# A change to a kernel

A Trainium2 kernel in raw Bass. Each change is traced through the code before it is run; then its result is given, and at the end why.

## The inputs

From the reference program:

~~~python
D_MODEL = 1024
BATCH = 1
SEQ = 512
DEPTH = 2
DEC_BATCH = 1
DEC_SEQ = 32
PAST_LEN = 512
CHUNK = 64
EPS = 1e-6
N_AB = (DEPTH + 1) // 2
N_C = DEPTH // 2
H_A = D_MODEL // 256
DK_A = 128
DV_A = 128
CONV_W = 4
A_QK = H_A * DK_A
A_V = H_A * DV_A
CONV_DIM = 2 * A_QK + A_V
H_B = D_MODEL // 256
HD_B = 128
B_W = H_B * HD_B
FOX_QBLK = 128
HQ_C = D_MODEL // 64
HKV_C = HQ_C // 4
G_C = HQ_C // HKV_C
HD_C = 64
WINDOW = 128
NB_C = WINDOW // CHUNK
H_X = 4
HD_X = 128
MEM_LEN = 256
D_FF = 4 * D_MODEL
AB_IN = CONV_DIM + A_V + 2 * H_A + 3 * B_W + H_B
AB_MIX = A_V + B_W
C_IN = (HQ_C + 2 * HKV_C) * HD_C
C_MIX = HQ_C * HD_C
kernel_name = 'hybrid_stream_gdn_fox_swa_step'
~~~

The reference program's inputs, by name, type and shape:

~~~text
x_prompt: float32 [1, 512, 1024]
mem_prompt: float32 [1, 256, 1024]
x_sample: float32 [1, 32, 1024]
state_gdn: float32 [1, 1, 4, 128, 128]
state_gdn_conv: float32 [1, 1, 3, 1536]
cache_fox_k: float32 [1, 1, 512, 4, 128]
cache_fox_v: float32 [1, 1, 512, 4, 128]
cache_fox_logf: float32 [1, 1, 512, 4]
cache_swa_k: float32 [1, 1, 128, 4, 64]
cache_swa_v: float32 [1, 1, 128, 4, 64]
cache_mem_k: float32 [2, 1, 256, 4, 128]
cache_mem_v: float32 [2, 1, 256, 4, 128]
g_mix: float32 [2, 1024]
w_in_ab: float32 [1, 1024, 3596]
conv_w_a: float32 [1, 4, 1536]
a_log_a: float32 [1, 4]
dt_bias_a: float32 [1, 4]
onorm_g_a: float32 [1, 128]
f_bias_b: float32 [1, 4]
w_out_ab: float32 [1, 1024, 1024]
w_in_c: float32 [1, 1024, 1536]
sinks_c: float32 [1, 16]
w_out_c: float32 [1, 1024, 1024]
g_mem: float32 [2, 1024]
w_xkv: float32 [2, 1024, 1024]
g_cross: float32 [2, 1024]
w_xq: float32 [2, 1024, 512]
w_xo: float32 [2, 512, 1024]
g_mlp: float32 [2, 1024]
w_up: float32 [2, 1024, 4096]
w_down: float32 [2, 4096, 1024]
g_final: float32 [1024]
~~~

## The kernel

This version passes the check below. Parts that the changes do not touch are left out, as marked.

~~~python
import concourse.bass as bass
from concourse import mybir
from contextlib import ExitStack
def build_program(nc, t):
    f32, f32r = mybir.dt.float32, mybir.dt.float32r
    ALU, ACT, AX = mybir.AluOpType, mybir.ActivationFunctionType, mybir.AxisListType
    D = t["x_prompt"].shape[2]
    NPT = t["x_prompt"].shape[1]
    NS = t["x_sample"].shape[1]
    N = NPT + NS
    HALF = N // 2
    KT = D // 128
    H = t["state_gdn"].shape[2]
# ... lines 14 to 16 left out
    PAD = CW - 1
# ... lines 18 to 24 left out
    TT = NPT // 128
    NTOK = TT + 1
    EPS = 1e-6
    BIG = 1e30
    TOK = [(j, 128 * j, 128) for j in range(TT)] + [(TT, NPT, NS)]
    UPAD = PAD + NPT + PAD + NS
    GATES = 3 * H
    LIN = {}
# ... lines 33 to 41 left out
        LIN[name] = (p, q, panels, tpp)
        DRAINED[name] = d
        p, q, d = p + panels, q + panels * tpp, d + panels * tpp // (2 if name[:3] == "mlp" else 1)
    PANELS = p
    def last_tile(name):
        return DRAINED[name] + LIN[name][2] * LIN[name][3]
    PER_LAYER = (2 + NB) * KT
    NORM_BASE = [0, KT, 2 * KT, PER_LAYER, PER_LAYER + KT, PER_LAYER + 2 * KT, 2 * PER_LAYER]
# ... lines 50 to 56 stand in the diff
    with ctx:
        def sem(name):
            return ctx.enter_context(nc.semaphore(name))
        cursor = [(nc.sbuf_base + 31) // 32 * 32]
        def place(name, shape, dt=f32, at=None):
            size = 4
            for n in shape[1:]:
                size *= n
            size = (size + 31) // 32 * 32
            if at is None:
                at = cursor[0]
                cursor[0] += size
            return nc.alloc_sbuf_tensor_at(name, shape, dt, offset=at)
        x = place("x", [128, KT, N])
        xh_at = cursor[0]
        xh = place("xh", [128, KT, N], f32r)
        xl_at = cursor[0]
# ... lines 74 to 84 left out
        ident = place("ident", [128, 128])
        ones = place("ones", [128, 128])
        upper = place("upper", [128, NPT])
        chunk_upper = place("chunk_upper", [128, 128])
        chunk_later = place("chunk_later", [128, 128])
        chunk_mask = place("chunk_mask", [128, 128])
# ... lines 91 to 96 stand in the diff
        NROW = 9 * KT + CW * NCONV + 1
        cols = place("cols", [128, NROW])
# ... lines 99 to 126 left out
        (ua, z, vb_f, kb_f, qb_f, vb_n, nF, PT0) = arena(
            ("ua", [128, NCONV, UPAD]), ("z", [128, H, N]),
            ("vb_f", [128, H, N]), ("kb_f", [128, H, N]), ("qb_f", [128, H, N]),
            ("vb_n", [128, NTOK, H * HD]), ("nF", [128, H, N]),
            ("PT0", [128, 2, 5 * 128]))
# ... lines 132 to 146 left out
        gates_start = peak[0] + 4 * 2 * N
# ... lines 148 to 157 left out
        more, end = region(gates_start)
        gates_raw = more("gates_raw", [128, NTOK, GATES])
        gate_tmp = more("gate_tmp", [128, NTOK, GATES])
        gates = more("gates", [128, NTOK, GATES])
# ... lines 162 to 176 stand in the diff
        mh, ml = mem_buf("mh", [128, KT, MEM], f32r), mem_buf("ml", [128, KT, MEM], f32r)
        kx_rows, vx_rows = mem_buf("kx_rows", [128, 2, H * HD]), mem_buf("vx_rows", [128, 2, H * HD])
# ... lines 179 to 193 left out
        LP = ctx.enter_context(nc.psum_tensor("LP", [128, 4, 512], f32))
        MP = ctx.enter_context(nc.psum_tensor("MP", [128, 4, 512], f32))
# ... lines 196 to 213 left out
        stored = sem("stored")
        relu_ready, hh_ready, hsq_ready, h_ready = (sem("relu_ready"), sem("hh_ready"), sem("hsq_ready"),
                                                    sem("h_ready"))
        gate_pe, gate_act, gate_dve = sem("gate_pe"), sem("gate_act"), sem("gate_dve")
        conv_act, conv_dve = sem("conv_act"), sem("conv_dve")
        turn_pe, turn_act = sem("turn_pe"), sem("turn_act")
        sc_ready, nm_ready, ex_ready, rr_ready = sem("sc_ready"), sem("nm_ready"), sem("ex_ready"), sem("rr_ready")
# ... lines 221 to 229 stand in the diff
        swa_loaded, swa_turned, swa_copied = sem("swa_loaded"), sem("swa_turned"), sem("swa_copied")
        y_scaled, y_turned, y_left, y_right, y_stored = (sem("y_scaled"), sem("y_turned"), sem("y_left"),
                                                         sem("y_right"), sem("y_stored"))
        arena_free = sem("arena_free")
        rows_pe, rows_act = sem("rows_pe"), sem("rows_act")
        head_sq, head_sum, head_ln, head_exp, head_mul = (sem("head_sq"), sem("head_sum"), sem("head_ln"),
# ... lines 236 to 239 left out
        s_zero, low_done = sem("s_zero"), sem("low_done")
# ... lines 241 to 244 left out
        def probs_of(u, columns):
            U = UNITS[u]
# ... lines 247 to 252 left out
        def fox_units(sample):
            out = []
            for h in range(H):
                hd = slice(h * HD, (h + 1) * HD)
                for j, a, P in (TOK[TT:] if sample else TOK[:TT]):
# ... lines 258 to 264 left out
                    out.append(unit(kind="fox", h=h, P=P, q=[qb_f[:, h, a:a + P]], keys=[keys], scale=HD ** -0.5,
                                    PT=PT0, v=v, D=HD, hi=xh[o], lo=xl[o]))
            return out
        def cross_units():
            out = []
            for h in range(0, H, 2):
                for j, a, P in TOK:
                    kT = kvT if j < TT else kxT
# ... lines 273 to 276 left out
                    out.append(unit(kind="cross", h=h, P=P, q=[q_x[:, g, a:a + P] for g in (h, h + 1)],
                                    keys=[[(kT[:, g, :], MEM)] for g in (h, h + 1)], scale=HD ** -0.5,
                                    PT=PTX, v=vv, D=HD, hi=xh[o], lo=xl[o]))
# ... lines 280 to 307 left out
        group("cross1", cross_units())
        def out_bank(U, u):
# ... lines 310 to 340 stand in the diff
        IN_B = (2, 3, 4, 5, 0, 1)
        def loads_of(name):
            l = int(name[-1]) if name[-1].isdigit() else 0
            if name in ("in_a", "in_b", "in_c", "mem0", "mem1", "xq0", "xq1", "out0", "out1"):
# ... lines 345 to 353 left out
        def _(sp):
# ... lines 355 to 449 left out
        def _(pool):
            n = [0]
            def step(inst):
                inst.then_inc(mask_done, 1)
                n[0] += 1
                pool.wait_ge(mask_done, n[0])
            def low_parts(s, need):
                pool.wait_ge(w_hi, need)
                pool.tensor_tensor(wl[s][:, :], stage[s][:, :], wh[s][:, :].bitcast(f32), ALU.subtract
                                   ).then_inc(w_lo, 1)
            def select(m, pattern, base, mult, op, fill):
                step(pool.affine_select(out=m, in_=m, pattern=pattern, base=base, channel_multiplier=mult,
                                        compare_op=op, fill=fill))
# ... lines 463 to 486 left out
            for n_, s in enumerate(LEVELS):
                part = level[:, n_, :].rearrange("p (b r c) -> p b r c", r=2, c=s)[:, :, 1, :]
                step(pool.memset(part, 1.0))
            for n_, s in enumerate(LEVELS):
                part = level[:, n_, :].rearrange("p (b r c) -> p b r c", r=2, c=s)[:, :, 1, :]
# ... lines 492 to 494 left out
            step(pool.iota(dist_s[:, :], [[-1, WIN + NS]], base=WIN, channel_multiplier=1,
                           allow_small_or_imprecise_dtypes=True))
            for n_, s in enumerate(LEVELS):
                part = level[:, n_, :].rearrange("p (b r c) -> p b r c", r=2, c=s)[:, :, 1, :]
# ... lines 499 to 506 stand in the diff
        def _(pe):
            TOKENS = ((0, HALF), (HALF, N))
            def block(slot, s, col, k, first, last, kt, halves, X):
                for n_, (w, part) in enumerate(((wh, 0), (wh, 1), (wl, 0))):
# ... lines 511 to 544 left out
            def one_pair(name, i, X, ready=None, kt=KT, halves=TOKENS, after_first=None, order=None,
                         between=None):
                p0, _, _, tpp = LIN[name]
# ... lines 548 to 731 left out
            pe.wait_ge(ol_ready, GROUP["fox_s"][0] + GROUP["fox_s"][1])
# ... lines 733 to 849 stand in the diff
                    for f in range(2 * H, 3 * H):
# ... lines 851 to 953 left out
        def _(act):
            n = [0]
            def step(inst):
                inst.then_inc(act_step, 1)
                n[0] += 1
            def settled():
                act.wait_ge(act_step, n[0])
            def store(dst, src):
                act.dma_start(dst, src).then_inc(stored, 16)
                STORES[0] += 1
# ... lines 964 to 1147 left out
            def head_rstd(f, scale):
# ... lines 1149 to 1151 left out
                act.activation(buf[:, :].rearrange("p (a n) -> p a n", a=2),
                               MP[:, 2 * (f % 2):2 * (f % 2) + 2, 0:HALF], ACT.Ln, bias=eps_col[:, :], scale=scale
                               ).then_inc(head_ln, 1)
                act.wait_ge(head_ln, f + 1)
                act.activation(buf[:, :], buf[:, :], ACT.Exp, scale=-0.5).then_inc(head_exp, 1)
# ... lines 1157 to 1214 stand in the diff
            for h in range(H + 2):
                if h < H:
                    head_square(2 * H + h, o_a[:, h, :])
# ... lines 1218 to 1344 left out
        def _(dve):
            n = [0]
            def step(inst):
                inst.then_inc(dve_step, 1)
                n[0] += 1
                return n[0]
            def after(count):
                dve.wait_ge(dve_step, count)
# ... lines 1353 to 1394 left out
                        dve.tensor_scalar(nm[0:P, u % 3, :], nm[0:P, u % 3, :], U["scale"], None, ALU.mult
                                          ).then_inc(nm_ready, 1)
# ... lines 1397 to 1532 left out
            for f in range(NCONV):
# ... lines 1534 to 1539 left out
                for i in range(CW):
                    if i == 0:
                        dve.tensor_scalar(b, ua[:, f, 0:NPT], conv_w(0, f), None, ALU.mult)
                        inst = dve.tensor_scalar(e, ua[:, f, PAD + NPT:PAD + NPT + NS], conv_w(0, f), None, ALU.mult)
                    else:
# ... lines 1545 to 1547 left out
                        inst = dve.scalar_tensor_tensor(out=e, in0=ua[:, f, PAD + NPT + i:PAD + NPT + i + NS],
# ... lines 1549 to 1557 left out
            attention("fox_p", delta_scales)
# ... lines 1559 to 1644 stand in the diff
                    dve.wait_ge(head_exp, f + 1)
                    dve.scalar_tensor_tensor(out=o_a[:, h, :], in0=o_a[:, h, :], scalar=column(ONORM),
# ... lines 1647 to 1649 left out
                    dve.tensor_tensor(o_a[:, h, :], o_a[:, h, :], z[:, h, :], ALU.mult).then_inc(head_y, 1)
# ... lines 1651 to 1654 left out
            def layer_end(l):
                for T in range(KT):
# ... lines 1657 to 1659 left out
                    if T == 2:
                        dve.wait_ge(mem_act, (KT + 1) * l + 1)
                        for c in range(MEM // 128):
                            inst = dve.tensor_scalar(m_rows[:, c, :], m_rows[:, c, :], mem_rs[:, c:c + 1], None,
# ... lines 1664 to 1770 left out
    _, np_, d = s["x_prompt"]
    ns = s["x_sample"][1]
    _, _, h, dk, dv = s["state_gdn"]
    cw, cdim = s["state_gdn_conv"][2:]
    win, hkv, hdc = s["cache_swa_k"][2:]
    depth, _, mem, hx, hdx = s["cache_mem_k"]
# ... lines 1777 to 1789 left out
~~~

## The check

Each version is built for the chip and then run in the instruction-level simulator with its race detector on. The run must end, and the outputs must be finite and agree with the reference within bounds. A version can fail by a data race, a semaphore race, a deadlock, NaN or inf, wrong values, a read of memory that it has not written, or a refusal by the build. The simulator fills memory that was never written with NaN and refuses most reads of bytes that still belong to an earlier tile.

## Change 1, to the kernel above

~~~diff
--- before.py
+++ after.py
@@ -50,7 +50,7 @@
     LATE_FIRST = [4, 5, 6, 7, 0, 1, 2, 3]
     RES = {"out0": 1, "xo0": 2, "out1": 4, "xo1": 5}
     FIRST_MASKS = 4
-    MASKS = 15 + 6 + 3 + 6 + 6 + 2 + 6 + 2
+    MASKS = 15 + 6 + 3 + 6 + 6 + 2 + 6 + 2 + 1 + 3
     GATE_LOGF = 6
     STORES_TOTAL = 2 + 2 * NTOK + 2 + 2 + 4 + 4
     ctx = ExitStack()
@@ -91,6 +91,7 @@
         chunk_rows = place("chunk_rows", [128, 2, 128])
         LEVELS = [1, 2, 4, 8, 16, 32]
         level = place("level", [128, len(LEVELS), 128])
+        chunk_ident = place("chunk_ident", [128, 64])
         diag_mask = place("diag_mask", [128, 128])
         dist_p = place("dist_p", [128, 256])
         dist_s = place("dist_s", [NS, WIN + NS])
@@ -162,15 +163,28 @@
         lf_past = more("lf_past", [128, PAST // 128, H])
         peak[0] = max(peak[0], end[0])
         delta_buf, delta_end = region(delta_at)
-        o_a = delta_buf("o_a", [128, H, N])
-        LT, Tm, TmT, Xm, BT, kn, vbt, kbe, vnew = [
-            delta_buf(n, [128, H, 128]) for n in ("LT", "Tm", "TmT", "Xm", "BT", "kn", "vbt", "kbe", "vnew")]
+        LT, Tm, TmT, Xm = [[delta_buf(f"{n}{c}", [128, H, 64 if c < 2 else NS]) for c in range(3)]
+                           for n in ("LT", "Tm", "TmT", "Xm")]
+        BT = [delta_buf(f"BT{c}", [128, 2, H, 64 if c < 2 else NS]) for c in range(3)]
         dec = Xm
-        AT, um, wT, qe, kd = [delta_buf(n, [128, 2, H, 128]) for n in ("AT", "um", "wT", "qe", "kd")]
-        S = delta_buf("S", [128, 3, H, 128])
-        gsm = delta_buf("gsm", [128, 2, 16])
-        eg = delta_buf("eg", [128, 2, 2, H])
-        assert delta_end[0] <= gates_start
+        AT = [delta_buf(f"AT{j}", [128, H, 64 if j < TT else NS]) for j in range(NTOK)]
+        kd = [place(f"kd{j}", [128, H, 128], at=xh_at + 4 * H * 128 * j) for j in range(TT)] + [
+            delta_buf("kd_s", [128, H, 128])]
+        vbt = [place(f"vbt{j}", [128, H, 128], at=xl_at + 4 * H * 128 * j) for j in range(TT)] + [
+            delta_buf("vbt_s", [128, H, 128])]
+        um = [place(f"um{j}", [128, H, 128], at=xl_at + 4 * H * 128 * j) for j in range(TT)] + [
+            delta_buf("um_s", [128, H, 128])]
+        assert 4 * H * 128 * TT <= 4 * H * N
+        at = delta_end[0]
+        kbe = [delta_buf(f"kbe{j}", [128, H, 128]) for j in range(NTOK)]
+        wT = [place(f"wT{j}", [128, H, 128 if j < TT else NS], at=at + 4 * H * 128 * j) for j in range(NTOK)]
+        grow = delta_buf("grow", [128, 2, H, 128])
+        vnew = delta_buf("vnew", [128, H, 128])
+        S = delta_buf("S", [128, 4, H, 128])
+        gsm = delta_buf("gsm", [128, NTOK, 16])
+        eg = delta_buf("eg", [128, NTOK, 2, H])
+        o_a = ua[:, 2 * H:3 * H, 0:N]
+        assert delta_end[0] <= gates_start, (delta_end[0], gates_start)
         mem_buf, mem_end = region(delta_at + 4 * H * N)
         m_rows = mem_buf("m_rows", [128, 2, D])
         m_squares = place("m_squares", [128, D], at=mem_end[0])
@@ -221,9 +235,11 @@
         p_ready, second_ready, sink_ready = sem("p_ready"), sem("second_ready"), sem("sink_ready")
         tr_ready, pt_ready, o_ready, oh_ready, ol_ready = (sem("tr_ready"), sem("pt_ready"), sem("o_ready"),
                                                            sem("oh_ready"), sem("ol_ready"))
-        inv_pe, inv_act, inv_dve = [[sem(f"inv_{e}{half}") for half in range(2)] for e in ("pe", "act", "dve")]
+        inv_pe, inv_act, inv_dve, inv_pool = [[sem(f"inv_{e}{c}") for c in range(3)]
+                                              for e in ("pe", "act", "dve", "pool")]
         rec_pe, rec_act, rec_dve = sem("rec_pe"), sem("rec_act"), sem("rec_dve")
-        row_pe, row_act, row_dve = sem("row_pe"), sem("row_act"), sem("row_dve")
+        sum_pe, sum_act, sum_dve = sem("sum_pe"), sem("sum_act"), sem("sum_dve")
+        turn_done, turn_used, grow_used = sem("turn_done"), sem("turn_used"), sem("grow_used")
         s_loaded = sem("s_loaded")
         mem_loaded, mem_act, mem_dve, mem_pe = sem("mem_loaded"), sem("mem_act"), sem("mem_dve"), sem("mem_pe")
         cross_loaded, cross_turned, cross_copied = sem("cross_loaded"), sem("cross_turned"), sem("cross_copied")
@@ -310,31 +326,53 @@
             bank = MP[0:U["D"], 2 + u % 2, 0:U["P"] * U["G"]]
             return bank.rearrange("p (g n) -> p g n", g=U["G"]) if U["G"] > 1 else bank
         SIZES = LEVELS[1:]
-        INV = {"pe": ["gram", "turns"] + [f"{w}{s}" for s in SIZES for w in ("x", "delta")] + ["uw"],
-               "act": ["gram", "turns"] + [f"x{s}" for s in SIZES] + ["uw"],
-               "dve": ["gram", "lower1", "turns"] + [w for s in SIZES[:-1] for w in (f"lower{s}", f"delta{s}")] + [
-                   f"delta{SIZES[-1]}"]}
-        REC = {"pe": ["ws0", "ds0", "o0", "ws1", "ds1", "o1"], "dve": ["ws0", "ds0", "ws1", "ds1"]}
-        def count_of(steps, name, j):
-            return j * len(steps) + steps.index(name) + 1
-        def delta_order(j):
-            main = []
-            if j < NTOK:
-                main = [("rows",), (0, "gram"), (1, "gram"), (0, "turns"), (1, "turns"), (0, "x2"), (0, "delta2"),
-                        (1, "x2")]
-                for s in SIZES[1:]:
-                    main += [(0, f"x{s}"), (1, f"delta{s // 2}"), (0, f"delta{s}"), (1, f"x{s}")]
-                main += [(1, f"delta{SIZES[-1]}"), (0, "uw"), (1, "uw")]
-            rec = []
-            if j:
-                nch = 2 if TOK[j - 1][2] == 128 else 1
-                rec = [("rec", f"{w}{c}") for c in range(nch) for w in ("ws", "ds", "o")]
+        STREAM = {0: 0, 1: 1, 2: 0, 3: 1, TT: 2}
+        ROUND = {0: 0, 1: 0, 2: 1, 3: 1, TT: 0}
+        WIDTH = {j: 64 if P == 128 else P for j, a, P in TOK}
+        assert TT == 4 and NS <= 32
+        def sizes_of(j):
+            return [n for n in SIZES if 2 * n <= WIDTH[j]]
+        def steps_of(j):
+            sizes = sizes_of(j)
+            pe = ["gram", "turns"]
+            dve = ["lower", "gram"]
+            for n in sizes:
+                pe += [f"x{n}"] + ([f"dt{n}"] if n != sizes[-1] else []) + [f"dtt{n}"]
+                dve += ([f"dt{n}"] if n != sizes[-1] else []) + [f"dtt{n}"]
+            return pe + ["uw"], ["gram", "turns"] + [f"x{n}" for n in sizes] + ["uw"], dve
+        INV_PE, INV_ACT, INV_DVE = zip(*[steps_of(j) for j in (0, 1, TT)])
+        def count_of(steps, name, r):
+            return r * len(steps) + steps.index(name) + 1
+        CHUNKS = [(TT, 0)] + [(j, c) for j in range(TT) for c in range(2)]
+        TURNS = [(kind, j) for kind in ("k", "v", "g") for j in (0, 1, TT)] + [
+            (kind, j) for kind in ("g", "k", "v") for j in (2, 3)]
+        GROWS = [j for kind, j in TURNS if kind == "g"]
+        OUTS = [TT] + list(range(TT))
+        def delta_order():
             out = []
-            for i in range(max(len(main), 1)):
-                out += main[i:i + 1]
-                if i >= 3 and (i - 3) % 4 == 0 or not main:
-                    out, rec = out + rec[:1], rec[1:]
-            return out + rec
+            turns = [("turn",) + t for t in TURNS]
+            recs = [("rec", name, j, c) for j, c in CHUNKS for name in ("ws", "ds", "o")]
+            for r, tiles in enumerate(((0, 1, TT), (2, 3))):
+                names = ["gram", "turns"] + [f"{w}{n}" for n in SIZES for w in ("x", "d")] + ["uw"]
+                later = [x for x in recs if r and x[2] in (0, 1, TT)]
+                for i, name in enumerate(names):
+                    for j in tiles:
+                        n = int(name[1:]) if name[0] in "xd" else 0
+                        if n and n not in sizes_of(j):
+                            continue
+                        out.append(("inv", name, j))
+                        if later and i:
+                            out.append(later.pop(0))
+                    if i < len(names) - 2 and turns and ROUND[turns[0][2]] == r:
+                        out.append(turns.pop(0))
+                out += later
+            return out + [x for x in recs if x[2] in (2, 3)]
+        DELTA = delta_order()
+        assert sum(x[0] == "turn" for x in DELTA) == len(TURNS)
+        def inv_bank(j, k):
+            return LP[:, 2 * STREAM[j] + k, :] if j < TT else MP[:, 2 + k, :]
+        def chunks_of(j):
+            return [slice(c * WIDTH[j], (c + 1) * WIDTH[j]) for c in range(2 if j < TT else 1)]
         MEM_PARTS = {4: (0, 1), 5: (2, 3, 4), 6: (5, 6, 7)}
         STORES = [0]
         block = ctx.enter_context(nc.Block())
@@ -499,8 +537,28 @@
                 select(part, [[2 * s, 64 // s], [0, s]], s - 1, -1, ALU.is_ge, 0.0)
             step(pool.memset(dist_p[0:64, 192:256], BIG))
             step(pool.memset(dist_p[64:128, 0:64], BIG))
+            step(pool.tensor_copy(level[64:128, :, 0:64], level[64:128, :, 64:128]))
+            step(pool.memset(chunk_ident[:, :], 0.0))
+            for c in range(2):
+                select(chunk_ident[:, :], [[-1, 64]], -64 * c, 1, ALU.not_equal, 1.0)
             assert n[0] == MASKS, n[0]
-            with pool.Fori(2, PANELS // 2) as i:
+            with pool.Fori(2, LIN["out0"][0] // 2 + 1) as i:
+                for s in range(2):
+                    low_parts(s, 2 * i + s + 1)
+            def level_mask(j, k):
+                s, r, P, C = STREAM[j], ROUND[j], TOK[j][2], WIDTH[j]
+                pool.wait_ge(inv_dve[s], count_of(INV_DVE[s], "lower", r))
+                if k >= 2:
+                    pool.wait_ge(inv_pe[s], count_of(INV_PE[s], f"x{SIZES[k - 2]}", r))
+                lower = level[0:P, k + 1, 0:C].rearrange("p (o n) -> p o n", o=1).to_broadcast([P, H, C])
+                pool.tensor_tensor(BT[s][0:P, k % 2, :, 0:C], LT[s][0:P, :, 0:C], lower, ALU.mult
+                                   ).then_inc(inv_pool[s], 1)
+            for what in DELTA:
+                if what[0] == "inv" and what[1] == "gram":
+                    level_mask(what[2], 0)
+                elif what[0] == "inv" and what[1][0] == "x" and int(what[1][1:]) < sizes_of(what[2])[-1]:
+                    level_mask(what[2], SIZES.index(int(what[1][1:])) + 1)
+            with pool.Fori(LIN["out0"][0] // 2 + 1, PANELS // 2) as i:
                 for s in range(2):
                     low_parts(s, 2 * i + s + 1)
         @block.tensor
@@ -733,117 +791,134 @@
             pe.wait_ge(head_mul, 2 * H)
             pe.wait_ge(conv_act, 2 + NCONV)
             pe.wait_ge(gate_act, 7)
-            def rows(j):
+            for j, a, P in TOK:
+                g4 = gates[0:P, j, H:2 * H]
+                for at, m in [(0, chunk_upper[0:P, 0:P]), (4, chunk_later[0:P, 0:P])]:
+                    pe.matmul(MP[0:P, 1, 16 * j + at:16 * j + at + 4], m, g4, start=True, stop=True,
+                              skip_group_check=True)
+                for c in range(len(chunks_of(j))):
+                    mm = pe.matmul(MP[:, 1, 16 * j + 8 + 4 * c:16 * j + 12 + 4 * c], chunk_rows[0:P, c, :], g4,
+                                   start=True, stop=True, skip_group_check=True)
+            mm.then_inc(sum_pe, 1)
+            def turn_in(kind, j):
                 _, a, P = TOK[j]
-                nch = 2 if P == 128 else 1
-                if j:
-                    pe.wait_ge(row_act, j)
-                if j >= 2:
-                    pe.wait_ge(rec_dve, count_of(REC["dve"], "ds1", j - 2))
-                    pe.wait_ge(rec_act, j - 1)
+                use = TURNS.index((kind, j))
+                if use:
+                    pe.wait_ge(turn_used, use)
                 for h in range(H):
-                    pe.matmul(MP[:, 0, h * P:h * P + P], gates[0:P, j, H + h:H + h + 1].to_broadcast([P, 128]),
-                              chunk_upper[0:P, 0:P], start=True, stop=True, skip_group_check=True)
-                g4 = gates[0:P, j, H:2 * H]
-                pe.matmul(MP[0:P, 3, 0:4], chunk_upper[0:P, 0:P], g4, start=True, stop=True, skip_group_check=True)
-                pe.matmul(MP[0:P, 3, 4:8], chunk_later[0:P, 0:P], g4, start=True, stop=True, skip_group_check=True)
-                for c in range(nch):
-                    mm = pe.matmul(MP[:, 3, 8 + 4 * c:12 + 4 * c], chunk_rows[0:P, c, :], g4,
-                                   start=True, stop=True, skip_group_check=True)
-                mm.then_inc(row_pe, 1)
-            def inverse(half, name, j):
+                    if kind == "g":
+                        mm = pe.matmul(MP[:, 0, h * P:h * P + P], gates[0:P, j, H + h:H + h + 1].to_broadcast([P, 128]),
+                                       chunk_upper[0:P, 0:P], start=True, stop=True, skip_group_check=True)
+                    else:
+                        source = ua[:, (H if kind == "k" else 2 * H) + h, a:a + P]
+                        mm = pe.transpose(MP[0:P, 0, 128 * h:128 * h + 128], source, ident[:, :])
+                mm.then_inc(turn_done, 1)
+            def inverse(name, j):
                 _, a, P = TOK[j]
-                b0, b1 = 2 * half, 2 * half + 1
-                heads = (2 * half, 2 * half + 1)
-                def dve_at(step_, jj=j):
-                    pe.wait_ge(inv_dve[half], count_of(INV["dve"], step_, jj))
-                def act_at(step_, jj=j):
-                    pe.wait_ge(inv_act[half], count_of(INV["act"], step_, jj))
+                s, r, C = STREAM[j], ROUND[j], WIDTH[j]
+                b0, b1, w, parts = inv_bank(j, 0), inv_bank(j, 1), H * C, chunks_of(j)
+                sizes = sizes_of(j)
+                def dve_at(step_):
+                    pe.wait_ge(inv_dve[s], count_of(INV_DVE[s], step_, r))
+                def act_at(step_, rr_=r):
+                    pe.wait_ge(inv_act[s], count_of(INV_ACT[s], step_, rr_))
                 def mm_(out, lhsT, rhs, start=True, stop=True):
                     return pe.matmul(out, lhsT, rhs, start=start, stop=stop, skip_group_check=True)
+                def each():
+                    return [(h, p) for h in range(H) for p in parts]
                 if name == "gram":
-                    if j:
-                        act_at("uw", j - 1)
-                        dve_at("delta32", j - 1)
-                    for i, h in enumerate(heads):
-                        g = gates[0:P, j, H + h:H + h + 1].to_broadcast([P, P])
-                        kT, qT = ua[:, H + h, a:a + P], ua[:, h, a:a + P]
-                        mm_(LP[0:P, b0, i * P:i * P + P], g, chunk_upper[0:P, 0:P], stop=False)
-                        mm_(LP[0:P, b0, i * P:i * P + P], ident[0:P, 0:P], chunk_mask[0:P, 0:P], start=False)
-                        mm_(LP[0:P, b0, (2 + i) * P:(3 + i) * P], gates[0:P, j, h:h + 1].to_broadcast([P, P]),
-                            ident[0:P, 0:P])
-                        mm_(LP[0:P, b1, i * P:i * P + P], kT, kT)
-                        mm = mm_(LP[0:P, b1, (2 + i) * P:(3 + i) * P], kT, qT)
+                    if r:
+                        act_at("uw", r - 1)
+                    for p in parts:
+                        m = chunk_mask[p, p].rearrange("p (o n) -> p o n", o=1).to_broadcast([C, H, C])
+                        mm_(b0[p, 0:w].rearrange("p (h n) -> p h n", h=H), ident[p, p], m, stop=False)
+                    for h, p in each():
+                        mm_(b0[p, h * C:h * C + C], gates[p, j, H + h:H + h + 1].to_broadcast([C, C]),
+                            chunk_upper[p, p], start=False)
+                    for h, p in each():
+                        mm_(b0[p, w + h * C:w + h * C + C], gates[p, j, h:h + 1].to_broadcast([C, C]), ident[p, p])
+                    for h, p in each():
+                        cols_ = slice(a + p.start, a + p.stop)
+                        out = b1[p, 0:2 * w].rearrange("p (t h n) -> p t h n", t=2, h=H)[:, :, h, :]
+                        mm = mm_(out, ua[:, H + h, cols_], ua[:, h:H + h + 1:H, cols_])
+                    mm.then_inc(inv_pe[s], 1)
                 elif name == "turns":
                     dve_at("gram")
-                    for i, h in enumerate(heads):
-                        pe.transpose(LP[0:P, b0, 128 * i:128 * i + 128], ua[:, H + h, a:a + P], ident[:, :])
-                        pe.transpose(LP[0:P, b0, 256 + 128 * i:384 + 128 * i], ua[:, 2 * H + h, a:a + P], ident[:, :])
-                        mm = pe.transpose(LP[0:P, b1, P * i:P * i + P], TmT[0:P, h, 0:P], ident[0:P, 0:P])
+                    for h, p in each():
+                        mm = mm_(b1[p, h * C:h * C + C], TmT[s][p, h, :], ident[p, p])
+                    mm.then_inc(inv_pe[s], 1)
                 elif name[0] == "x":
-                    s = int(name[1:])
-                    if s == 2:
+                    k = sizes.index(int(name[1:]))
+                    pe.wait_ge(inv_pool[s], r * len(sizes) + k + 1)
+                    if k:
+                        dve_at(f"dt{sizes[k - 1]}")
+                    else:
                         act_at("turns")
-                    dve_at(f"lower{s // 2}")
-                    for i, h in enumerate(heads):
-                        mm = mm_(LP[0:P, b0, i * P:i * P + P], BT[0:P, h, 0:P], Tm[0:P, h, 0:P])
-                elif name[:5] == "delta":
-                    act_at("x" + name[5:])
-                    dve_at("gram" if name == "delta2" else f"delta{int(name[5:]) // 2}")
-                    for i, h in enumerate(heads):
-                        if name != "delta32":
-                            mm_(LP[0:P, b1, i * P:i * P + P], TmT[0:P, h, 0:P], Xm[0:P, h, 0:P])
-                        mm = mm_(LP[0:P, b1, (2 + i) * P:(3 + i) * P], Xm[0:P, h, 0:P], TmT[0:P, h, 0:P])
+                    for h, p in each():
+                        mm = mm_(b0[p, h * C:h * C + C], BT[s][p, k % 2, h, :], Tm[s][p, h, :])
+                    mm.then_inc(inv_pe[s], 1)
+                elif name[0] == "d":
+                    k = sizes.index(int(name[1:]))
+                    act_at(f"x{sizes[k]}")
+                    if k:
+                        dve_at(f"dtt{sizes[k - 1]}")
+                    if k < len(sizes) - 1:
+                        for h, p in each():
+                            mm = mm_(b0[p, w + h * C:w + h * C + C], TmT[s][p, h, :], Xm[s][p, h, :])
+                        mm.then_inc(inv_pe[s], 1)
+                    for h, p in each():
+                        mm = mm_(b1[p, h * C:h * C + C], Xm[s][p, h, :], TmT[s][p, h, :])
+                    mm.then_inc(inv_pe[s], 1)
                 else:
-                    dve_at("delta32")
-                    for i, h in enumerate(heads):
-                        mm_(LP[0:P, b0, 128 * i:128 * i + 128], TmT[0:P, h, 0:P], vbt[0:P, h, :])
-                        mm = mm_(LP[:, b0, 256 + P * i:256 + P * i + P], kbe[0:P, h, :], TmT[0:P, h, 0:P])
-                mm.then_inc(inv_pe[half], 1)
-            def recurrence(name, j):
+                    dve_at(f"dtt{sizes[-1]}")
+                    pe.wait_ge(turn_used, max(TURNS.index(("k", j)), TURNS.index(("v", j))) + 1)
+                    def w_part(p):
+                        for h in range(H):
+                            at = h * P + p.start
+                            mm = mm_(b1[:, at:at + C], kbe[j][p, h, :], TmT[s][p, h, :])
+                        return mm
+                    mm = w_part(parts[0])
+                    for h, p in each():
+                        mm = mm_(b0[p, 128 * h:128 * h + 128], TmT[s][p, h, :], vbt[j][p, h, :])
+                    if len(parts) > 1:
+                        mm = w_part(parts[1])
+                    mm.then_inc(inv_pe[s], 1)
+            def recurrence(name, j, c):
                 _, a, P = TOK[j]
-                c, par = int(name[-1]), j % 2
-                C = 64 if P == 128 else P
-                r = slice(c * C, c * C + C)
+                q, p = CHUNKS.index((j, c)), chunks_of(j)[c]
                 old = 2 if j == TT else c
-                if name[:2] == "ws":
+                if name == "ws":
                     if c == 0:
-                        for half in range(2):
-                            pe.wait_ge(inv_act[half], count_of(INV["act"], "uw", j))
-                        pe.wait_ge(row_dve, j + 1)
-                        if j:
-                            pe.wait_ge(rec_dve, count_of(REC["dve"], "ds1", j - 1))
-                        else:
-                            pe.wait_ge(s_zero, 1)
-                        if j == TT:
-                            pe.wait_ge(s_loaded, 16)
+                        pe.wait_ge(inv_act[STREAM[j]], count_of(INV_ACT[STREAM[j]], "uw", ROUND[j]))
+                    if q:
+                        pe.wait_ge(rec_dve, 2 * q)
                     else:
-                        pe.wait_ge(rec_dve, count_of(REC["dve"], "ds0", j))
+                        pe.wait_ge(s_loaded, 16)
+                        pe.wait_ge(sum_act, 1)
+                    if q == 1:
+                        pe.wait_ge(s_zero, 1)
                     for h in range(H):
-                        mm = pe.matmul(MP[0:P, 1, 128 * h:128 * h + 128], wT[:, par, h, 0:P], S[:, old, h, :],
+                        mm = pe.matmul(MP[0:P, 1, 128 * h:128 * h + 128], wT[j][:, h, 0:P], S[:, old, h, :],
                                        start=True, stop=True, skip_group_check=True)
-                elif name[:2] == "ds":
-                    pe.wait_ge(rec_dve, count_of(REC["dve"], f"ws{c}", j))
+                elif name == "ds":
+                    pe.wait_ge(rec_dve, 2 * q + 1)
                     for h in range(H):
-                        mm = pe.matmul(MP[:, 1, 128 * h:128 * h + 128], kd[r, par, h, :], vnew[r, h, :],
+                        mm = pe.matmul(MP[:, 1, 128 * h:128 * h + 128], kd[j][p, h, :], vnew[p, h, :],
                                        start=True, stop=True, skip_group_check=True)
                 else:
-                    if j and c == 0:
-                        pe.wait_ge(rec_act, j)
+                    if c == 0:
+                        pe.wait_ge(grow_used, GROWS.index(j) + 1)
+                        if OUTS.index(j):
+                            pe.wait_ge(rec_act, OUTS.index(j))
                     for h in range(H):
-                        o = MP[:, 2, P * h + c * C:P * h + c * C + C]
-                        pe.matmul(o, S[:, old, h, :], qe[:, par, h, r], start=True, stop=False, skip_group_check=True)
-                        mm = pe.matmul(o, vnew[r, h, :], AT[r, par, h, r], start=False, stop=True,
+                        o = MP[:, 2, P * h + p.start:P * h + p.stop]
+                        pe.matmul(o, S[:, old, h, :], ua[:, h, a + p.start:a + p.stop], start=True, stop=False,
+                                  skip_group_check=True)
+                        mm = pe.matmul(o, vnew[p, h, :], AT[j][p, h, :], start=False, stop=True,
                                        skip_group_check=True)
                 mm.then_inc(rec_pe, 1)
-            for j in range(NTOK + 1):
-                for what in delta_order(j):
-                    if what[0] == "rows":
-                        rows(j)
-                    elif what[0] == "rec":
-                        recurrence(what[1], j - 1)
-                    else:
-                        inverse(*what, j)
+            for what in DELTA:
+                {"inv": inverse, "turn": turn_in, "rec": recurrence}[what[0]](*what[1:])
             pe.wait_ge(rec_act, NTOK)
             def out0_reads(i):
                 if i == H:
@@ -1157,58 +1232,63 @@
             act.wait_ge(ol_ready, sum(GROUP["fox_s"]))
             act.wait_ge(stored, 16 * STORES[0])
             act.dma_start(S[:, 2, :, :], t["state_gdn"][0, 0].rearrange("h k v -> k h v")).then_inc(s_loaded, 16)
-            def rows(j):
+            act.wait_ge(sum_pe, 1)
+            small = MP[:, 1, 0:16 * NTOK].rearrange("p (j n) -> p j n", n=16)
+            for P, part in ((128, slice(0, TT)), (NS, slice(TT, NTOK))):
+                act.activation(gsm[0:P, part, 0:4], small[0:P, part, 0:4], ACT.Copy, scale=-1.0)
+                act.activation(gsm[0:P, part, 4:12], small[0:P, part, 0:8], ACT.Exp)
+            act.activation(eg[:, 0:TT, :, :].rearrange("p j c h -> p j (c h)"), small[:, 0:TT, 8:16], ACT.Exp)
+            act.activation(eg[:, TT, 0, :], small[:, TT, 8:12], ACT.Exp).then_inc(sum_act, 1)
+            act.wait_ge(sum_act, 1)
+            def turn_in(kind, j):
                 _, a, P = TOK[j]
-                nch, par = (2 if P == 128 else 1), j % 2
-                act.wait_ge(row_pe, j + 1)
-                act.activation(qe[:, par, :, 0:P], MP[:, 0, 0:H * P].rearrange("p (h n) -> p h n", h=H), ACT.Exp)
-                act.activation(gsm[0:P, par, 0:4], MP[0:P, 3, 0:4], ACT.Copy, scale=-1.0)
-                act.activation(gsm[0:P, par, 4:12], MP[0:P, 3, 0:8], ACT.Exp)
-                act.activation(eg[:, par, 0:nch, :].rearrange("p c h -> p (c h)"), MP[:, 3, 8:8 + 4 * nch], ACT.Exp
-                               ).then_inc(row_act, 1)
-            def inverse(half, name, j):
+                use = TURNS.index((kind, j))
+                if kind == "k":
+                    return
+                act.wait_ge(turn_done, use + 1)
+                if kind == "v":
+                    for h in range(H):
+                        inst = act.activation(vbt[j][0:P, h, :], MP[0:P, 0, 128 * h:128 * h + 128], ACT.Copy,
+                                              scale=gates[0:P, j, h:h + 1])
+                else:
+                    m = GROWS.index(j)
+                    if m >= 2:
+                        act.wait_ge(grow_used, m - 1)
+                    inst = act.activation(grow[:, m % 2, :, 0:P],
+                                          MP[:, 0, 0:H * P].rearrange("p (h n) -> p h n", h=H), ACT.Exp)
+                inst.then_inc(turn_used, 1)
+            def inverse(name, j):
                 _, a, P = TOK[j]
-                b0, b1, par, h0 = 2 * half, 2 * half + 1, j % 2, 2 * half
-                hs = slice(h0, h0 + 2)
-                if name[:5] == "delta":
+                s, r, C = STREAM[j], ROUND[j], WIDTH[j]
+                b0, b1, w = inv_bank(j, 0), inv_bank(j, 1), H * C
+                if name[0] == "d":
                     return
-                act.wait_ge(inv_pe[half], count_of(INV["pe"], name, j))
-                def two_heads(bank, at, n_, rows_=P):
-                    return LP[0:rows_, bank, at:at + 2 * n_].rearrange("p (h n) -> p h n", h=2)
+                act.wait_ge(inv_pe[s], count_of(INV_PE[s], name, r))
+                def heads(bank, n_, rows_=P):
+                    return bank[0:rows_, 0:H * n_].rearrange("p (h n) -> p h n", h=H)
                 if name == "gram":
-                    act.wait_ge(row_act, j + 1)
-                    for i in range(2):
-                        inst = act.activation(dec[0:P, h0 + i, 0:P], LP[0:P, b0, i * P:i * P + P], ACT.Exp,
-                                              bias=gsm[0:P, par, h0 + i:h0 + i + 1])
+                    for h in range(H):
+                        inst = act.activation(dec[s][0:P, h, :], b0[0:P, h * C:h * C + C], ACT.Exp,
+                                              bias=gsm[0:P, j, h:h + 1])
                 elif name == "turns":
-                    act.copy(kn[0:P, hs, :], two_heads(b0, 0, 128))
-                    for i in range(2):
-                        act.activation(vbt[0:P, h0 + i, :], LP[0:P, b0, 256 + 128 * i:384 + 128 * i], ACT.Copy,
-                                       scale=gates[0:P, j, h0 + i:h0 + i + 1])
-                    inst = act.copy(Tm[0:P, hs, 0:P], two_heads(b1, 0, P))
+                    inst = act.copy(Tm[s][0:P, :, :], heads(b1, C))
                 elif name[0] == "x":
-                    inst = act.copy(Xm[0:P, hs, 0:P], two_heads(b0, 0, P))
+                    inst = act.copy(Xm[s][0:P, :, :], heads(b0, C))
                 else:
-                    act.copy(um[0:P, par, hs, :], two_heads(b0, 0, 128))
-                    inst = act.copy(wT[:, par, hs, 0:P], two_heads(b0, 256, P, 128))
-                inst.then_inc(inv_act[half], 1)
-            def recurrence(name, j):
+                    act.copy(wT[j][:, :, 0:P], heads(b1, P, 128))
+                    inst = act.copy(um[j][0:P, :, :], heads(b0, 128))
+                inst.then_inc(inv_act[s], 1)
+            def recurrence(name, j, c):
                 _, a, P = TOK[j]
-                if name == ("o1" if P == 128 else "o0"):
-                    act.wait_ge(rec_pe, count_of(REC["pe"], name, j))
+                if name == "o" and c == len(chunks_of(j)) - 1:
+                    act.wait_ge(rec_pe, 3 * CHUNKS.index((j, c)) + 3)
                     act.copy(o_a[:, :, a:a + P], MP[:, 2, 0:H * P].rearrange("p (h n) -> p h n", h=H)
                              ).then_inc(rec_act, 1)
-            for j in range(NTOK + 1):
-                for what in delta_order(j):
-                    if what[0] == "rows":
-                        rows(j)
-                    elif what[0] == "rec":
-                        recurrence(what[1], j - 1)
-                    else:
-                        inverse(*what, j)
-            act.wait_ge(rec_dve, count_of(REC["dve"], "ds0", TT))
+            for what in DELTA:
+                {"inv": inverse, "turn": turn_in, "rec": recurrence}[what[0]](*what[1:])
+            act.wait_ge(rec_dve, 2 * len(CHUNKS))
             store(t["o_p_gdn_state"][0, 0].rearrange("h k v -> k h v"), S[:, 0, :, :])
-            store(t["o_s_gdn_state"][0, 0].rearrange("h k v -> k h v"), S[:, 1, :, :])
+            store(t["o_s_gdn_state"][0, 0].rearrange("h k v -> k h v"), S[:, 3, :, :])
             act.wait_ge(rec_act, NTOK)
             act.wait_ge(stored, 16 * STORES[0])
             act.nop().then_inc(arena_free, 1)
@@ -1559,86 +1639,75 @@
             attention("fox_s")
             dve.wait_ge(gate_act, 7)
             dve.memset(S[:, 0, :, :], 0.0).then_inc(s_zero, 1)
-            def rows(j):
+            dve.wait_ge(sum_act, 1)
+            for P, part in ((128, slice(0, TT)), (NS, slice(TT, NTOK))):
+                inst = dve.tensor_tensor(gsm[0:P, part, 12:16], gates[0:P, part, 0:H], gsm[0:P, part, 4:8], ALU.mult)
+            inst.then_inc(sum_dve, 1)
+            dve.wait_ge(sum_dve, 1)
+            def turn_in(kind, j):
                 _, a, P = TOK[j]
-                par = j % 2
-                dve.wait_ge(row_act, j + 1)
-                dve.tensor_tensor(gsm[0:P, par, 12:16], gates[0:P, j, 0:H], gsm[0:P, par, 4:8], ALU.mult)
-                dve.tensor_tensor(qe[:, par, :, 0:P], qe[:, par, :, 0:P], ua[:, 0:H, a:a + P], ALU.mult
-                                  ).then_inc(row_dve, 1)
-            def inverse(half, name, j):
+                use = TURNS.index((kind, j))
+                if kind == "k":
+                    dve.wait_ge(turn_done, use + 1)
+                    kn = MP[0:P, 0, :].rearrange("p (h n) -> p h n", h=H)
+                    def over(at):
+                        return gsm[0:P, j, at:at + 4].rearrange("p (h o) -> p h o", o=1).to_broadcast([P, H, 128])
+                    dve.tensor_tensor(kbe[j][0:P, :, :], kn, over(12), ALU.mult)
+                    dve.tensor_tensor(kd[j][0:P, :, :], kn, over(8), ALU.mult).then_inc(turn_used, 1)
+                elif kind == "g":
+                    s = STREAM[j]
+                    dve.wait_ge(turn_used, use + 1)
+                    dve.wait_ge(inv_pe[s], count_of(INV_PE[s], "gram", ROUND[j]))
+                    qT = ua[:, 0:H, a:a + P]
+                    dve.tensor_tensor(qT, qT, grow[:, GROWS.index(j) % 2, :, 0:P], ALU.mult).then_inc(grow_used, 1)
+            def inverse(name, j):
                 _, a, P = TOK[j]
-                b0, b1, par, h0 = 2 * half, 2 * half + 1, j % 2, 2 * half
-                hs = slice(h0, h0 + 2)
-                def two_heads(bank, at):
-                    return LP[0:P, bank, at:at + 2 * P].rearrange("p (h n) -> p h n", h=2)
+                s, r, C = STREAM[j], ROUND[j], WIDTH[j]
+                b0, b1, w, sizes = inv_bank(j, 0), inv_bank(j, 1), H * C, sizes_of(j)
+                def heads(bank, at):
+                    return bank[0:P, at:at + w].rearrange("p (h n) -> p h n", h=H)
                 def over(m):
-                    return m.rearrange("p (o n) -> p o n", o=1).to_broadcast([P, 2, P])
-                def done(inst):
-                    inst.then_inc(inv_dve[half], 1)
-                def mask(s):
-                    return dve.tensor_tensor(BT[0:P, hs, 0:P], LT[0:P, hs, 0:P],
-                                             over(level[0:P, LEVELS.index(s), 0:P]), ALU.mult)
+                    return m.rearrange("p (o n) -> p o n", o=1).to_broadcast([P, H, C])
+                LT_, TmT_, dec_ = LT[s][0:P, :, :], TmT[s][0:P, :, :], dec[s][0:P, :, :]
                 if name == "gram":
-                    dve.wait_ge(inv_act[half], count_of(INV["act"], "gram", j))
-                    c = step(dve.tensor_tensor(LT[0:P, hs, 0:P], two_heads(b1, 0), dec[0:P, hs, 0:P], ALU.mult))
-                    d_ = step(dve.tensor_tensor(AT[0:P, par, hs, 0:P], two_heads(b1, 2 * P), dec[0:P, hs, 0:P],
-                                                ALU.mult))
+                    dve.wait_ge(inv_act[s], count_of(INV_ACT[s], "gram", r))
+                    c = step(dve.tensor_tensor(LT_, heads(b1, w), dec_, ALU.mult))
+                    dve.tensor_tensor(AT[j][0:P, :, :], heads(b1, 0), dec_, ALU.mult)
                     after(c)
-                    c = step(dve.tensor_tensor(LT[0:P, hs, 0:P], LT[0:P, hs, 0:P], two_heads(b0, 2 * P), ALU.mult))
+                    dve.tensor_tensor(LT_, LT_, heads(b0, w), ALU.mult).then_inc(inv_dve[s], 1)
+                    dve.wait_ge(inv_dve[s], count_of(INV_DVE[s], "lower", r))
+                    c = step(dve.tensor_tensor(TmT_, LT_, over(level[0:P, 0, 0:C]), ALU.mult))
                     after(c)
-                    c = step(mask(1))
-                    after(c)
-                    done(dve.tensor_tensor(TmT[0:P, hs, 0:P], over(ident[0:P, 0:P]), BT[0:P, hs, 0:P], ALU.subtract))
-                elif name == "turns":
-                    dve.wait_ge(inv_dve[half], count_of(INV["dve"], "gram", j))
-                    done(mask(2))
-                    dve.wait_ge(row_dve, j + 1)
-                    dve.wait_ge(inv_act[half], count_of(INV["act"], "turns", j))
-                    for i in range(2):
-                        dve.tensor_scalar(kbe[0:P, h0 + i, :], kn[0:P, h0 + i, :], gsm[0:P, par, 12 + h0 + i:13 + h0 + i],
-                                          None, ALU.mult)
-                        inst = dve.tensor_scalar(kd[0:P, par, h0 + i, :], kn[0:P, h0 + i, :],
-                                                 gsm[0:P, par, 8 + h0 + i:9 + h0 + i], None, ALU.mult)
-                    done(inst)
-                elif name[:5] == "delta":
-                    s = int(name[5:])
-                    dve.wait_ge(inv_pe[half], count_of(INV["pe"], name, j))
-                    dve.wait_ge(inv_dve[half], count_of(INV["dve"], "turns" if s == 2 else f"delta{s // 2}", j))
-                    if s < SIZES[-1]:
-                        dve.tensor_tensor(Tm[0:P, hs, 0:P], Tm[0:P, hs, 0:P], two_heads(b1, 0), ALU.subtract)
-                        done(mask(2 * s))
-                    done(dve.tensor_tensor(TmT[0:P, hs, 0:P], TmT[0:P, hs, 0:P], two_heads(b1, 2 * P), ALU.subtract))
-            def recurrence(name, j):
-                _, a, P = TOK[j]
-                c, par = int(name[-1]), j % 2
-                C = 64 if P == 128 else P
-                r = slice(c * C, c * C + C)
-                old, new = (2, 1) if j == TT else (c, 1 - c)
-                if name[0] == "o":
-                    return
-                dve.wait_ge(rec_pe, count_of(REC["pe"], name, j))
-                if name[:2] == "ws":
-                    inst = dve.tensor_tensor(vnew[r, :, :], um[r, par, :, :],
-                                             MP[r, 1, :].rearrange("p (h n) -> p h n", h=H), ALU.subtract)
-                else:
-                    if j or c:
-                        dve.wait_ge(rec_dve, count_of(REC["dve"], f"ws{c}", j))
+                    dve.tensor_tensor(TmT_, over(chunk_ident[0:P, 0:C]), TmT_, ALU.subtract).then_inc(inv_dve[s], 1)
+                elif name[0] == "d":
+                    k = sizes.index(int(name[1:]))
+                    names = [f"dt{sizes[k]}"] if k < len(sizes) - 1 else []
+                    for step_ in names + [f"dtt{sizes[k]}"]:
+                        dve.wait_ge(inv_pe[s], count_of(INV_PE[s], step_, r))
+                        if step_[:3] == "dtt":
+                            dve.wait_ge(inv_dve[s], count_of(INV_DVE[s], f"dtt{sizes[k - 1]}" if k else "gram", r))
+                            dve.tensor_tensor(TmT_, TmT_, heads(b1, 0), ALU.subtract).then_inc(inv_dve[s], 1)
+                        else:
+                            T_ = Tm[s][0:P, :, :]
+                            if k:
+                                dve.wait_ge(inv_dve[s], count_of(INV_DVE[s], f"dt{sizes[k - 1]}", r))
+                            dve.tensor_tensor(T_, T_, heads(b0, w), ALU.subtract).then_inc(inv_dve[s], 1)
+            def recurrence(name, j, c):
+                q, p = CHUNKS.index((j, c)), chunks_of(j)[c]
+                old, new = (2, 3) if j == TT else (c, 1 - c)
+                if name == "ws":
+                    dve.wait_ge(rec_pe, 3 * q + 1)
+                    dve.tensor_tensor(vnew[p, :, :], um[j][p, :, :], MP[p, 1, :].rearrange("p (h n) -> p h n", h=H),
+                                      ALU.subtract).then_inc(rec_dve, 1)
+                elif name == "ds":
+                    dve.wait_ge(rec_pe, 3 * q + 2)
                     for h in range(H):
                         inst = dve.scalar_tensor_tensor(out=S[:, new, h, :], in0=S[:, old, h, :],
-                                                        scalar=eg[:, par, c, h:h + 1],
+                                                        scalar=eg[:, j, c, h:h + 1],
                                                         in1=MP[:, 1, 128 * h:128 * h + 128], op0=ALU.mult, op1=ALU.add)
-                inst.then_inc(rec_dve, 1)
-            for j in range(NTOK + 1):
-                if j == NTOK:
-                    dve.wait_ge(s_loaded, 16)
-                for what in delta_order(j):
-                    if what[0] == "rows":
-                        rows(j)
-                    elif what[0] == "rec":
-                        recurrence(what[1], j - 1)
-                    else:
-                        inverse(*what, j)
+                    inst.then_inc(rec_dve, 1)
+            for what in DELTA:
+                {"inv": inverse, "turn": turn_in, "rec": recurrence}[what[0]](*what[1:])
             for h in range(H + 1):
                 if h < H:
                     f = 2 * H + h
~~~

### Trace

1. Hunks in order.
- `MASKS` grows by 1 + 3; new `chunk_ident` [128, 64].
- Delta buffers: `LT, Tm, TmT, Xm, BT` per stream (3); `kd` over `xh`; `vbt` and `um` both over `xl`; `wT` over `kbe`; `S` has 4 slots; `o_a` moves onto the v part of `ua`.
- Semaphores: `inv_*[3]`, `inv_pool`, `sum_*`, `turn_done`, `turn_used`, `grow_used`.
- Schedule: `DELTA`; `inv_bank` gives LP 0/1, LP 2/3, MP 2/3.
- Pool: mask repacking, `level_mask`, split `Fori`.
- PE, ACT, DVE: sums in MP bank 1, turns in MP bank 0, inverses on 64-wide chunks, recurrence.

2. Mask count. One `tensor_copy`, one `memset`, two `select` give 4 steps, equal to 1 + 3. The copy's halves `0:64` and `64:128` do not overlap. `chunk_ident` is filled where `p - col - 64c == 0`, the identity per chunk.

3. `DELTA` by hand. `names` has 8 + 5 = 13 entries (gram, turns, x/d for 2, 4, 8, 16, 32, uw), so turns are placed for i < 11. Round 0 pops k0, k1, k4, v0, v1, v4, g0, g1, g4 at i = 0..8; round 1 pops g2, g3, k2, k3, v2, v3 at i = 0..5. All 15 are placed. `later` holds 15 recs (chunks (4,0), (0,0), (0,1), (1,0), (1,1)), popped from i = 1 after each inverse step: ws4, ds4, o4, ws00, and so on.

4. Is MP bank 0 handed over correctly? PE waits `turn_used >= use`; each turn gives one increment, from DVE for k and from ACT for v and g. Two engines increment, yet each increment follows `turn_done >= use + 1`, which follows the previous increment, so the values form one chain. `grow[:, m % 2]` is rewritten after `act.wait_ge(grow_used, m - 1)`: m = 2 waits for 1, the reader of slot 0. The DVE overwrite of `qT` waits on `inv_pe` "gram", the last reader of raw q.

5. Aliases. `um[j]` over `vbt[j]` and `wT[j]` over `kbe[j]`: ACT writes them after `inv_pe` "uw", attached to the last matmul; the Trainium skill, "TensorE: Matmul & The Clock Gate", states that matmuls complete in program order, so the reads are finished. `o_a` over v in `ua`: head h of `o_a` is `ua[:, 2H + h, 0:N]`, columns `a:a+P`, the same columns that turn v of tile j reads. The copy for tiles 2 and 3 comes after uw, which waits `turn_used` past the v turn. `kd`, `vbt` over `xh`, `xl`: offset 2048·j bytes stays below 4·H·N = 8704; which k-tiles the fox outputs occupy is set in lines left out.

6. MP bank 1. The sums use columns 16j..16j+15, at most 79. Tile 4 writes only 72..75 on 128 partitions, and ACT reads `small[:, TT, 8:12]` only; columns 64..71 are written and read on `0:NS`. The first overwrite, ws4, waits `sum_act >= 1`. Later ws waits `rec_dve >= 2q`, ds waits `2q + 1`: q = 1 waits 2 (ds4 read), then 3. `vnew` rewritten by DVE after `rec_pe >= 3q + 1`, which implies o of q−1 ended.

7. MP bank 2 as output bank. o4 follows ws4, which waits ACT "uw" of stream 2, the last read of banks 2 and 3. o for j = 0 waits `rec_act >= 1`. The c = 1 group's start clears bits but leaves the c = 0 data intact.

8. `S` slots. (0,0) reads slot 0, writes 1; (0,1) reads 1, writes 0. ds of (0,1) on DVE writes slot 0 after `rec_pe >= 8`, and o(0,0) is increment 6. o(0,1) reads slot 1 (increment 9), rewritten after `rec_pe >= 11`. Ordered by count.

9. Accumulation in gram. Per chunk p one start matmul covers columns 0:256 on its own quadrants (0-63, 64-127), the `start=False` matmuls follow for all heads, and only then do the beta matmuls at `w + h*C` start and clear bits. No open group is broken. Widths: 2w = 512 columns, one bank.

10. Counts. `INV_PE` = gram, turns, x2, dt2, dtt2, x4, … ; `INV_ACT` = gram, turns, x2, x4, …; `INV_DVE` = lower, gram, dt2, dtt2, … . Pool writes `BT[k % 2]` after PE x of k−2; in round 1, k = 0 and 1 wait on "lower" of r = 1, far after round 0. `LT` is rewritten in round 1 after PE x32, which waited for pool's last mask.

11. Can two engines be in `b0` together? The new layout puts X in `b0[:, 0:w]` and the dt product in `b0[:, w:2w]`, one bank, same partitions. PE x2 writes `0:w`; ACT reads it and signals; PE dt2 waits `act_at("x2")`, writes `w:2w`; DVE reads it after `inv_pe` dt2; meanwhile PE writes dtt2 into `b1`. PE x4 waits `dve_at("dt2")`. ACT reads x4 after that. The chain is serial, so `b0` is never shared. First write x2: `act_at("turns")` follows PE turns, which follows DVE "gram", after DVE's read of `heads(b0, w)`. `b1`: dtt4 waits `dve_at("dtt2")`; dtt2 follows ACT x2, after turns was read. DVE's unsignalled `AT` read of `b1` precedes later signalled DVE instructions.

12. Do the row tiles collide? `each()` alternates p = 0:64 and 64:128. For x, d and turns the outputs sit on different quadrants, so no bank × quadrant is shared. In uw, `w_part` writes `b1[:, at:at + C]` on all 128 partitions from rows 0:64 and then rows 64:128. The Trainium skill, "PSUM — Partial Sum Buffer", states that writes from different row tiles of one tiling mode into one bank × quadrant collide unless software synchronises them. Between the two calls stand eight `b0` matmuls, alternating row tiles, and no semaphore. The last of them uses rows 64:128 and matmuls end in order, so the overlap is unlikely but is closed by spacing only. In the recurrence, o(c=0) ends on rows 0:64 in bank 2 and o(c=1) follows ws and ds with semaphore waits.

13. Gram operands. `heads(b1, 0)` versus `heads(b1, w)`: rhs `ua[:, h:H+h+1:H, cols_]` gives q at t = 0 and k at t = 1; `AT` takes offset 0 (k·q), `LT` takes w (k·k). `gsm[12:16]` is read after `dve.wait_ge(sum_dve, 1)`. ACT's bias read follows `act.wait_ge(sum_act, 1)`. `Tm` users: DVE dt2 follows PE dt2, after ACT turns.

14. Deadlock? DVE turn g of round 1 (g2) waits gram r = 1, earlier in `DELTA`. o4 waits `grow_used >= 3`, given in round 0. Pool finishes panels up to `out0` before the masks; whether those `w_hi` values arrive before the delta phase depends on lines left out. The same holds for `m_rows` at `delta_at + 4*H*N` against the new delta buffers, and for the space assert.

15. Weighing. No certain fault appears in the printed lines. The riskiest new access is the second `w_part` into `b1`, kept apart only by the `b0` matmuls placed after `mm = w_part(parts[0])`; next come the `xh`/`xl` aliases and the pool loop bound. The forecast is a pass, with a race as the likeliest failure.

Verdict before the run: it passes the check (chance of passing: 57 in 100).

### Result

The version failed with a data race.

~~~text
PsumBankConflict: PSUM bank conflict (core 0): PE WRITE(LP) and the earlier PE WRITE(LP) both use PSUM bank 1, partitions 0-31, and nothing orders them: the earlier instruction is PE instruction #2122 and engine PE is only synchronized with PE instructions through #2110. PSUM collision: two Tensor Engine matmuls from different row tiles (stationary operands at SBUF partitions 0 and 64, tiling mode 64x128) write the same PSUM bank quadrant (partitions 0-127 and 0-127) without ordering. The PE array runs different row tiles of one tiling mode concurrently; on trn2 this is NRT error 1004 (PSUM_COLLISION) at 4 or more fp32 columns per matmul and silently wrong sums at 1-2 columns.
Prior Instruction I-2782 :  PE Matmult out=[dt.float32@LP_set+896:[[2048, 128], [1, 64]]] in=[dt.float32@TmT0_121_set+192:[[256, 64], [1, 64]], dt.float32@kbe0_150_set+384:[[512, 64], [1, 128]]] start_tensor_calc=True stop_tensor_calc=True tile_size=(64, 128) tile_position=(0, 0) 
Current Instruction I-2791 :  PE Matmult out=[dt.float32@LP_set+576:[[2048, 128], [1, 64]]] in=[dt.float32@TmT0_121_set+16384:[[256, 64], [1, 64]], dt.float32@kbe0_150_set+32768:[[512, 64], [1, 128]]] start_tensor_calc=True stop_tensor_calc=True tile_size=(64, 128) tile_position=(64, 0) 
~~~

## Trying a fix

Step 12 found it: in `uw`, `w_part(parts[0])` and `w_part(parts[1])` write `b1`, here LP bank 1, from `kbe0` row tiles 0 and 64. PE is synchronized only through #2110, short of #2122. A wait on the first part's own increment must precede the second.

~~~diff
--- before.py
+++ after.py
@@ -340,5 +340,5 @@
                 pe += [f"x{n}"] + ([f"dt{n}"] if n != sizes[-1] else []) + [f"dtt{n}"]
                 dve += ([f"dt{n}"] if n != sizes[-1] else []) + [f"dtt{n}"]
-            return pe + ["uw"], ["gram", "turns"] + [f"x{n}" for n in sizes] + ["uw"], dve
+            return pe + ["w", "uw"], ["gram", "turns"] + [f"x{n}" for n in sizes] + ["uw"], dve
         INV_PE, INV_ACT, INV_DVE = zip(*[steps_of(j) for j in (0, 1, TT)])
         def count_of(steps, name, r):
@@ -878,8 +878,9 @@
                             mm = mm_(b1[:, at:at + C], kbe[j][p, h, :], TmT[s][p, h, :])
                         return mm
-                    mm = w_part(parts[0])
+                    w_part(parts[0]).then_inc(inv_pe[s], 1)
                     for h, p in each():
                         mm = mm_(b0[p, 128 * h:128 * h + 128], TmT[s][p, h, :], vbt[j][p, h, :])
                     if len(parts) > 1:
+                        pe.wait_ge(inv_pe[s], count_of(INV_PE[s], "w", r))
                         mm = w_part(parts[1])
                     mm.then_inc(inv_pe[s], 1)
~~~

The wait completes all four matmuls of the first row tile before the second tile writes `b1`. The new name `w` gives every stream one more PE increment per round, and `count_of` shifts the later counts with it, so ACT still waits for `uw`. The wait needs only earlier PE work, so no cycle arises. What remains is what the first fault may hide: the `xh`/`xl` aliases, the output columns in `ua`, or the pool split, all resting partly on left-out lines. Chance of passing: 77 in 100.

The patched version passed the check.

The pass confirms that the wait orders the two row tiles and that the extra increment breaks no later count; the patched version was not run on a chip. The patch cures the fault. On the 128-token tiles it replaces queue order alone between the two `w_part` calls with a wait for the first to complete. Putting `w_part(parts[1])` into a free bank would be another place. The forecast's remaining doubts were partly guesses at left-out lines.

## Why change 1 failed

The deciding rule comes from the Trainium skill, "PSUM — Partial Sum Buffer": software must synchronise writes from different row tiles of one tiling mode into one bank × quadrant; here it applies even on disjoint columns. Before the change the stationary operand was `kbe[0:P, h, :]`, a single row tile, so the slices could not meet.

On trn2 such a collision at 64 columns per matmul gives error 1004. Whether eight intervening matmuls keep this pair apart on a chip, the runs do not show.

The trace in hindsight. Step 12 had the pair, the rule and the missing semaphore, then discounted them: "the overlap is unlikely but is closed by spacing only". It let distance in the queue count as ordering. In-order completion fixes which matmul ends first; it does not make a later one start after an earlier one has ended, and row tiles run concurrently.

The gap holds on every schedule and for each of the four 128-token tiles. Step 15 repeated "kept apart only by the `b0` matmuls", which describes an unordered pair, yet said "No certain fault appears". Its own finding called for a forecast of failure by a data race.

The counts in steps 2, 3, 5 and 8 hold. The `xh`/`xl` aliases and the pool loop bound, suspected in step 15, are unchanged in the patched version, which passed.

To carry over. When a change splits a stationary operand into slices in different row tiles, here starting at partitions 0 and 64, list the bank and output partitions of each resulting matmul. Where two slices of one tiling mode write the same bank × quadrant, look for separate banks, or a semaphore wait or an explicit drain between them; for the race detector, other matmuls placed in between do not order them.
